# A change to a kernel

A Trainium2 kernel in Tile. Each change is traced through the code before it is run; then its result is given, and at the end why.

## The inputs

From the reference program:

~~~python
D_MODEL = 1024
BATCH = 1
SEQ = 512
DEPTH = 1
HEAD_DIM = 64
N_HEADS = D_MODEL // HEAD_DIM
SWA_Q_HEADS = 3 * N_HEADS // 8
NSA_Q_HEADS = SWA_Q_HEADS
FOX_HEADS = N_HEADS - SWA_Q_HEADS - NSA_Q_HEADS
KV_HEADS = 2
GQA_GROUP = SWA_Q_HEADS // KV_HEADS
Q_BLOCK = 128
SWA_WINDOW = 128
CMP_BLOCK = 32
CMP_STRIDE = 16
SEL_BLOCK = 64
SEL_TOP_N = 8
NSA_WINDOW = 512
SEL_Q_CHUNK = 32
SEL_FORCE = 1.0e4
FORGET_BIAS_INIT = 3.0
N_EXPERTS = 32
TOP_K = 4
D_EXPERT = D_MODEL
SWIGLU_LIMIT = 7.0
SWIGLU_ALPHA = 1.702
MOE_BLOCK = 128
LN_EPS = 1e-5
FOX_W = FOX_HEADS * HEAD_DIM
SWA_QW = SWA_Q_HEADS * HEAD_DIM
NSA_QW = NSA_Q_HEADS * HEAD_DIM
KV_W = KV_HEADS * HEAD_DIM
COL_SIZES = (FOX_W, FOX_W, FOX_W, FOX_HEADS,
             SWA_QW, KV_W, KV_W,
             NSA_QW, KV_W, KV_W, KV_W, KV_W, KV_W, KV_W, 3 * NSA_Q_HEADS)
N_IN_COLS = sum(COL_SIZES)
FOX_F_OFFSET = 3 * FOX_W
kernel_name = "hybrid_fox_swa_nsa_moe_deepnorm"
_drawn_inputs = setup_inputs
def setup_inputs(seed: int = 0) -> dict:
    key = jax.random.key(seed)
    ks = jax.random.split(key, 18)
    beta = (8.0 * DEPTH) ** -0.25
    L, D = DEPTH, D_MODEL
    def nrm(k, shape, scale):
        return scale * jax.random.normal(k, shape, jnp.float32)
    x = nrm(ks[0], (BATCH, SEQ, D), 1.0)
    w_in = nrm(ks[1], (L, D, N_IN_COLS), D ** -0.5)
    b_in = nrm(ks[2], (L, N_IN_COLS), 0.01).at[:, FOX_F_OFFSET:FOX_F_OFFSET + FOX_HEADS].add(FORGET_BIAS_INIT)
    sinks = nrm(ks[3], (L, SWA_Q_HEADS), 0.5)
    cmp_pe = nrm(ks[4], (L, 2, CMP_BLOCK, HEAD_DIM), 0.02)
    cmp_w1 = nrm(ks[5], (L, 2, CMP_BLOCK * HEAD_DIM, HEAD_DIM), (CMP_BLOCK * HEAD_DIM) ** -0.5)
    cmp_w2 = nrm(ks[6], (L, 2, HEAD_DIM, HEAD_DIM), HEAD_DIM ** -0.5)
    w_out = nrm(ks[7], (L, D, D), beta * D ** -0.5)
    ln1_g = 1.0 + nrm(ks[8], (L, D), 0.02)
    ln1_b = nrm(ks[9], (L, D), 0.02)
    router_w = nrm(ks[10], (L, D, N_EXPERTS), D ** -0.5)
    router_b = nrm(ks[11], (L, N_EXPERTS), 0.01)
    w_gate_up = nrm(ks[12], (L, N_EXPERTS, D, 2 * D_EXPERT), D ** -0.5)
    b_gate_up = nrm(ks[13], (L, N_EXPERTS, 2 * D_EXPERT), 0.01)
    w_down = nrm(ks[14], (L, N_EXPERTS, D_EXPERT, D), beta * D_EXPERT ** -0.5)
    b_down = nrm(ks[15], (L, N_EXPERTS, D), 0.01)
    ln2_g = 1.0 + nrm(ks[16], (L, D), 0.02)
    ln2_b = nrm(ks[17], (L, D), 0.02)
    return {"x": x, "w_in": w_in, "b_in": b_in, "sinks": sinks,
            "cmp_pe": cmp_pe, "cmp_w1": cmp_w1, "cmp_w2": cmp_w2, "w_out": w_out,
            "ln1_g": ln1_g, "ln1_b": ln1_b, "router_w": router_w, "router_b": router_b,
            "w_gate_up": w_gate_up, "b_gate_up": b_gate_up, "w_down": w_down,
            "b_down": b_down, "ln2_g": ln2_g, "ln2_b": ln2_b}
def setup_inputs(seed=0):
    import zlib
    import numpy as np
    out = dict(_drawn_inputs(seed))
    spreads = {}
    factors = {'sinks': 4.712,
     'cmp_pe': 8.0,
     'router_b': 3.604,
     'b_gate_up': 8.0,
     'b_down': 8.0,
     'ln2_g': 2.858,
     'ln2_b': 2.874}
    for name, (base, spread) in spreads.items():
        noise = np.random.default_rng([zlib.crc32(name.encode()), seed]).standard_normal(out[name].shape)
        drawn = base * np.exp(spread * noise) if base else spread * noise
        out[name] = jnp.asarray(drawn.astype(out[name].dtype))
    for name, factor in factors.items():
        out[name] = (out[name] * factor).astype(out[name].dtype)
    return out
~~~

## The kernel

This version passes the check below. Parts that the changes do not touch are left out, as marked.

~~~python
from contextlib import ExitStack
import concourse.bass as bass
import concourse.tile as tile
from concourse import mybir
from concourse._compat import with_exitstack
FT = mybir.dt.float32
I32 = mybir.dt.int32
BF = mybir.dt.bfloat16
FR = mybir.dt.float32r
U32 = mybir.dt.uint32
AF = mybir.ActivationFunctionType
OP = mybir.AluOpType
# ... lines 13 to 15 left out
P = 128
S = 512
D = 1024
NT = S // P
HD = 64
NC_CMP = 31
NE = 32
TOPK = 4
SL, NG, NQ = 32, 3, 4
CAP = SL * NG
G = 3 * NE
# ... lines 27 to 46 left out
def layer(ctx, tc, x, w_in, b_in, sinks, cmp_pe, cmp_w1, cmp_w2, w_out, ln1_g, ln1_b,
# ... lines 48 to 52 left out
    consts = ctx.enter_context(tc.tile_pool(name="consts", bufs=1))
    dpool = ctx.enter_context(tc.tile_pool(name="dpool", bufs=1, space=DRAM))
    x1d = dpool.tile([S * NQ, 256], FT, name="x1d")
    accd = dpool.tile([S * NQ, 256], FT, name="accd")
    chunks = []
    order = []
    for e in range(NE + 1):
        if e < NE:
            order += [("gu", e, k) for k in range(8)]
        if e > 0:
            order += [("dn", e - 1, n) for n in range(4)]
    wt = {}
    state = {"next": 0}
    def fetch(pool, pin=False):
        kind, e, k = order[state["next"]]
        t = pool.tile([P, 2, 1024], FT, name="wring", tag="wring")
        if kind == "gu":
# ... lines 70 to 79 left out
    def ring_pool(n):
        p = ctx.enter_context(tc.tile_pool(name=f"ring{len(slots)}", bufs=n, side="left", reuse_waits="tile"))
        slots.extend([p] * n)
    def x1_pool():
        p = ctx.enter_context(tc.tile_pool(name="x1p", bufs=1, side="left", reuse_waits="tile"))
        return (p.tile([P, NT, 1024], FT, name="x1all"), p.tile([G, 2048], BF, name="bpart"),
                p.tile([G, NE], BF, name="bsel"))
# ... lines 87 to 89 left out
    routing, x1all, bpart, bsel = attention(tc, locals())
    moe(ctx, tc, locals())
def attention(tc, env):
# ... lines 93 to 98 left out
    def pool(stack, name, bufs=1, **kw):
        return stack.enter_context(tc.tile_pool(name=name, bufs=bufs, side="right" if stack is right else "left",
# ... lines 101 to 107 left out
    psum = right.enter_context(tc.tile_pool(name="psum", bufs=2, space=PSUM))
    late = ExitStack()
    mix_n = late.enter_context(tc.tile_pool(name="mix_n", bufs=1, side="right", reuse_waits="tile"))
    wp = late.enter_context(tc.tile_pool(name="wp", bufs=3, side="right", reuse_waits="tile"))
    nsa = ExitStack()
    nsap = nsa.enter_context(tc.tile_pool(name="nsap", bufs=1, side="right", reuse_waits="tile"))
    proj = ExitStack()
    xp = proj.enter_context(tc.tile_pool(name="xp", bufs=1, side="left"))
    cmp_ = ExitStack()
    cp = cmp_.enter_context(tc.tile_pool(name="cmp", bufs=1, side="left"))
# ... lines 118 to 128 left out
    def load_piece(segs, k0=0, k1=8):
        n = sum(m for _, m in segs)
        raw = wp.tile([P, 1096], FT, name="raw", tag="raw", bufs=2)
        v = raw[:, :(k1 - k0) * n].rearrange("p (k c) -> p k c", c=n)
        o = 0
        for c0, m in segs:
            nc.sync.dma_start(v[:, :, o:o + m], win[:, k0:k1, c0:c0 + m])
            o += m
        return raw, n, k1 - k0
# ... lines 138 to 198 left out
    def proj_t(c0, row):
# ... lines 200 to 203 left out
        ps = psum.tile([P, S], FT, name="pjt", tag="pj")
        for q in ((0, 256), (256, S)) if row == R_NKC else ((0, S),):
            qs = slice(*q)
            for k in range(8):
                for n_, (a, b) in enumerate(((wh, xh), (wh, xl), (wl, xh))):
                    nc.tensor.matmul(ps[:, qs], a[:, k, :], b[:, k, qs], start=(k == 0 and n_ == 0),
                                     stop=(k == 7 and n_ == 2))
        t = work.tile([P, S], FT, name="q32", tag="q32", bufs=2)
        nc.scalar.activation(t, ps, AF.Identity, bias=bscl[:, row:row + 1], scale=scl[:, row:row + 1])
        return t
    HALF = [slice(0, HD), slice(HD, P)]
    def query_pair(c0, row, dst0, dst1, eng=nc.vector):
        t = proj_t(c0, row)
        for h, d in enumerate((dst0, dst1)):
# ... lines 218 to 220 left out
    def key_pair(c0, row, dst0, dst1, eng=nc.vector):
        t = proj_t(c0, row)
        for h, (dh, dl) in enumerate((dst0, dst1)):
# ... lines 224 to 228 left out
    def proj_v(segs, dst, bias):
        n = sum(m for _, m in segs)
        halves = [split_piece(load_piece(segs, 4 * a, 4 * a + 4)) for a in range(2)]
        for t in range(NT):
            ps = psum.tile([P, S], FT, name="pjv", tag="pj")
            for k in range(8):
                wh, wl = halves[k // 4]
                ts = slice(t * P, (t + 1) * P)
                for n_, (a, b) in enumerate(((xh, wh), (xh, wl), (xl, wh))):
                    nc.tensor.matmul(ps[:, :n], a[:, k, ts], b[:, k % 4, :], start=(k == 0 and n_ == 0),
                                     stop=(k == 7 and n_ == 2))
            nc.vector.tensor_add(dst[:, t, :], ps[:, :n], bias)
# ... lines 241 to 250 left out
    for u, (c0, row) in enumerate(((C_NKC, R_NKC), (C_NVC, R_NVC))):
# ... lines 252 to 254 left out
        w1c.append(w1t)
# ... lines 256 to 260 left out
        xs.append(x2)
# ... lines 262 to 278 left out
    for u in range(2):
        blk = cp.tile([P, 16, 2, NC_CMP], FT, name="blk", tag="c4", bufs=6)
        for h in range(2):
            src = xs[u][:, h]
            wnd = bass.AP(tensor=src.tensor, offset=src.offset, ap=[list(src.ap[0]), [2, 16], [16, NC_CMP]])
            (nc.gpsimd if h else nc.vector).tensor_tensor(blk[:, :, h, :], wnd,
                                                          peT[:, u, :, None].to_broadcast([P, 16, NC_CMP]), op=OP.add)
# ... lines 286 to 327 left out
    for a, m in ((0, 4), (1, 2)):
# ... lines 329 to 334 left out
        cst.append(t)
# ... lines 336 to 347 left out
    nc.vector.tensor_tensor(cmf, cmf, nmc[:, :, None].to_broadcast([P, 24, 32]), op=OP.subtract)
# ... lines 349 to 355 left out
    nc.vector.tensor_tensor(cmf, cmf, dnc.rearrange("p i h -> p (i h)")[:, :, None].to_broadcast([P, 24, 32]),
# ... lines 357 to 367 left out
    def scores(q, ks, i, k0, n, extra=None):
        ps = psum.tile([P, S], FT, name="sc", tag="sc", bufs=3)
        ops = [(q[:, i * P:(i + 1) * P], k[:, k0:k0 + n]) for k in ks] + ([extra] if extra else [])
        for n_, (a, b) in enumerate(ops):
            nc.tensor.matmul(ps[:, :n], a, b, start=(n_ == 0), stop=(n_ == len(ops) - 1))
        return ps
    def soft(ps, n, bias, slope, init, nm, den, pr=None):
        if pr is None:
            pr = work.tile([P, S], FT, name="pr", tag="pr", bufs=6)
        nc.vector.tensor_tensor_reduce(pr[:, :n], ps, bias, slope, init, OP.add, OP.min, nm)
        nc.scalar.activation(pr[:, :n], pr[:, :n], AF.Exp, bias=nm, scale=-1.0, accum_out=den)
        return pr
    def probs_t(pr, n, r, pool=False, more=None):
        if pool:
            nc.gpsimd.tensor_tensor(pr[:, :n], pr[:, :n], r.to_broadcast([P, n]), op=OP.mult)
# ... lines 383 to 387 left out
        if more is not None:
            sb = more.tile([P, S], FT, name="ptn", tag="ptn", bufs=PTN)
# ... lines 390 to 406 left out
    for i in range(NT):
        n = (i + 1) * P
        ot = psum.tile([P, S], FT, name="ot", tag="ot", bufs=1)
        for c in range(3):
# ... lines 411 to 413 left out
            for h in range(2):
                hh = 2 * c + h
                for b in range(2):
                    ps = scores(nq[hh], [k[hh // 3][:, b] for k in (nkh, nkl)], i, 0, n)
                    prs[h][b] = soft(ps[:, :n], n, bn[:, S - n:], NSA_SL[hh], 1e38, nm[:, h, b:b + 1],
# ... lines 419 to 439 left out
    fp = fox.enter_context(tc.tile_pool(name="fox", bufs=1, side="left", reuse_waits="tile"))
# ... lines 441 to 458 left out
    for h in range(4):
        for t in range(NT):
            nc.tensor.matmul(cps[32 * h:32 * (h + 1), t * P:], lf[:, t, h:h + 1].to_broadcast([P, 32]),
# ... lines 462 to 467 left out
    part = fp.tile([P, S], BF, name="cpart")
    dec = fp.tile([P, S], BF, name="dec")
    nc.vector.tensor_copy(part, cr)
    nc.gpsimd.tensor_tensor(cr, cr, part, op=OP.subtract)
    nc.vector.tensor_scalar(dec, part, sel[:, 0:1], None, op0=OP.mult)
    for j in (1, 2):
        part = fp.tile([P, S], BF, name="cpart")
        nc.vector.tensor_copy(part, cr)
        if j == 1:
            nc.gpsimd.tensor_tensor(cr, cr, part, op=OP.subtract)
        nc.vector.scalar_tensor_tensor(dec, part, sel[:, j:j + 1], dec, op0=OP.mult, op1=OP.add)
# ... lines 479 to 485 left out
    mix_fs = mixs.enter_context(tc.tile_pool(name="mix_fs", bufs=1, side="right", reuse_waits="tile"))
    mfh = mix_fs.tile([P, 5, S], FR, name="mfh")
    mfl = mix_fs.tile([P, 5, S], FR, name="mfl")
    for i in range(NT):
        n = (i + 1) * P
        ot = psum.tile([P, S], FT, name="ot", tag="ot", bufs=1)
        for c in range(2):
# ... lines 493 to 495 left out
            for h in range(2):
                hh = 2 * c + h
                r = slice(32 * hh, 32 * (hh + 1))
                ps = scores(fq[hh], fk[hh], i, 0, n, (routing.on[r, :], dec[r, :n]))
                prs.append(soft(ps[:, :n], n, mz[:, S - n:], 1.0, 1e38, nm[:, h:h + 1], den[:, h:h + 1]))
# ... lines 501 to 510 left out
    sp = swa.enter_context(tc.tile_pool(name="swa", bufs=1, side="right", reuse_waits="tile"))
# ... lines 512 to 518 left out
    nc.vector.tensor_scalar(bs, bd, float(P), BIG, op0=OP.is_ge, op1=OP.mult)
# ... lines 520 to 534 left out
    x1all, bpart, bsel = env["x1_pool"]()
    env["ring_pool"](NA[0])
    outq = []
    def load_out(q):
        cs = slice(q * 256, (q + 1) * 256)
        for a in range(2):
# ... lines 541 to 543 left out
            outq.append((raw, 256, 4))
# ... lines 545 to 547 left out
    for j, src in enumerate((env["ln1_g"], env["ln1_b"])):
# ... lines 549 to 554 left out
    for j, src in enumerate((env["ln1_g"], env["ln1_b"])):
        nc.sync.dma_start(gbr[8 * j:8 * j + 8, :], src.rearrange("o (k p) -> (o k) p", p=P))
    for i in range(NT):
        k0 = max(0, i - 1) * P
        n = (i + 1) * P - k0
        ot = psum.tile([P, S], FT, name="ot", tag="ot", bufs=1)
        for c in range(3):
# ... lines 562 to 564 left out
            for h in range(2):
                hh = 2 * c + h
                ps = scores(sq[hh], skt[hh // 3], i, k0, n)
                prs.append(soft(ps[:, :n], n, bs[:, 256 - n:], SWA_SL[hh], nsink[:, hh:hh + 1], nm[:, h:h + 1],
# ... lines 569 to 577 left out
            for j in range(nb):
                for h in range(2):
                    v0 = (2 * c + h) // 3 * HD
                    nc.tensor.matmul(ot[HALF[h], c * P:(c + 1) * P], sv[:, k0 // P + j, v0:v0 + HD],
                                     pts[h][:, j * P:(j + 1) * P], start=(j == 0), stop=(j == nb - 1))
        mix_out(ot, 3, mfh, mfl, 2, i)
    sel = rsm.tile([G, NE], FT, name="esel")
    nc.vector.tensor_reduce(sel, ident[:G, :G].rearrange("p (j e) -> p e j", j=3), AX.X, OP.add)
    nc.vector.tensor_copy(bsel, sel)
    for c in range(4):
# ... lines 588 to 591 left out
        nc.scalar.copy(bpart[:, cs], r[:G, :])
        nc.vector.tensor_tensor(r[:G, :], r[:G, :], bpart[:, cs], op=OP.subtract)
        for j in (1, 2):
            nc.scalar.copy(bpart[j * NE:(j + 1) * NE, cs], r[j * NE:(j + 1) * NE, :])
        j = slice(2 * NE, G)
        nc.vector.tensor_tensor(r[j, :], r[j, :], bpart[j, cs], op=OP.subtract)
        nc.scalar.copy(bpart[j, cs], r[j, :])
# ... lines 599 to 602 left out
    def fold():
# ... lines 604 to 607 left out
        for j in range(2):
            for k in range(8):
                nc.tensor.matmul(rps[:, j * NE:(j + 1) * NE], gbT[:, j, k:k + 1].to_broadcast([P, P]), rw[:, k, :],
# ... lines 611 to 613 left out
        nc.vector.tensor_tensor(rw, rw, gbT[:, 0, :, None].to_broadcast([P, 8, NE]), op=OP.mult)
    x1t = [[None, None] for _ in range(NT)]
    def turn(t, q):
        a, k0 = q // 2, q % 2 * 2
        if k0 == 0:
# ... lines 619 to 624 left out
        nc.scalar.copy(x1t[t][a][:, k0:k0 + 2], pt[:, :256].rearrange("p (k q) -> p k q", k=2))
    def router(t, rs):
# ... lines 627 to 632 left out
        routing.pick(small, work, psum, t, lg)
    NORM = ["pp", "vv", "pp", "vp"]
    def norm(t, mv, rs):
# ... lines 636 to 644 left out
        nc.sync.dma_start(env["x1d"].rearrange("(s c) d -> s (c d)", c=NQ)[t * P:(t + 1) * P, :], x1all[:, t, :])
# ... lines 646 to 650 left out
    def product(q, t, rows, first, last, ps, parts):
        ts = slice(t * P, (t + 1) * P)
        for r in rows:
            mh, ml, c = mix[r]
            wh, wl = parts[r // 4]
            for n_, (a, b) in enumerate(((mh, wh), (mh, wl), (ml, wh))):
                nc.tensor.matmul(ps, a[:, c, ts], b[:, r % 4, :], start=(first and r == rows[0] and n_ == 0),
                                 stop=(last and r == rows[-1] and n_ == 2), skip_group_check=True)
    def residual(q, t, ps):
        cs = slice(q * 256, (q + 1) * 256)
        nc.vector.scalar_tensor_tensor(x1all[:, t, cs], x1all[:, t, cs], ALPHA, ps, op0=OP.mult, op1=OP.add)
        nc.vector.bn_stats(st[:, t, q, :], x1all[:, t, cs])
    for q in range(4):
        parts = [split_piece(outq.pop(0)) for _ in range(2)]
# ... lines 665 to 671 left out
        if q < 3:
            pss = [psum.tile([P, 2, 256], FT, name="op", tag="pj") for _ in range(2)]
            halves = ([5, 6, 7, 4], [0, 1, 2, 3]) if q == 0 else ([4, 5, 6, 7], [0, 1, 2, 3])
            for n_, rows in enumerate(halves):
                for t in range(NT):
                    product(q, t, rows, n_ == 0 and t % 2 == 0, n_ == 1, pss[t // 2][:, t % 2], parts)
# ... lines 678 to 680 left out
        else:
# ... lines 682 to 691 left out
            for t in range(NT):
                ps = psum.tile([P, S], FT, name="op", tag="pj")
                product(q, t, list(range(8)), True, True, ps[:, :256], parts)
                residual(q, t, ps[:, :256])
# ... lines 696 to 706 left out
    return routing, x1all, bpart, bsel
class Routing:
    def __init__(self, tc, pool, dist):
# ... lines 710 to 712 left out
        self.msk = pool.tile([P, NT, NE], BF, name="msk")
        self.pos = pool.tile([P, NE, NT], FT, name="pos")
        self.val = pool.tile([P, NE, NT, 5], BF, name="val")
# ... lines 716 to 721 left out
        self.us = pool.tile([P, P], BF, name="us")
# ... lines 723 to 727 left out
        self.ix0 = pool.tile([P, 1, NG], I32, name="ix0")
        self.gw0 = pool.tile([P, 1, NG], FT, name="gw0")
        self.on = pool.tile([P, P], BF, name="on")
        nc.gpsimd.memset(self.on, 1.0)
        self.slot = pool.tile([P, NG * P], BF, name="slot")
        nc.gpsimd.iota(self.slot, pattern=[[SL, NG], [0, NQ], [1, SL]], base=0, channel_multiplier=0, **kw)
# ... lines 734 to 740 left out
        nc.vector.tensor_scalar(self.cm, self.cm, -float(NQ), None, op0=OP.add)
        self.big = pool.tile([P, 1], FT, name="big")
        nc.vector.tensor_scalar(self.big, pio, float(NQ * S), self.cm, op0=OP.add, op1=OP.subtract)
    def pick(self, small, work, psum, t, lg):
# ... lines 745 to 747 left out
        nc.vector.max(v8, lg)
        nc.vector.max_index(i8, v8, lg)
        idf = small.tile([P, TOPK], FT, name="idf", tag="idf")
        nc.vector.tensor_copy(idf, i8[:, :TOPK])
        oh = small.tile([P, NE, TOPK], FT, name="oh", tag="oh", bufs=2)
        nc.vector.tensor_tensor(oh, self.ie[:, :, None].to_broadcast([P, NE, TOPK]),
                                idf[:, None, :].to_broadcast([P, NE, TOPK]), op=OP.is_equal)
        mf = self.mf[:, t, :]
        nc.vector.tensor_reduce(mf, oh, AX.X, OP.add)
        nc.vector.tensor_copy(msk[:, t, :], mf)
        pp = psum.tile([P, 512], FT, name="pp", tag="sc", bufs=3)
        for u in range(t + 1):
            nc.tensor.matmul(pp[:, :NE], self.us if u == t else self.on, msk[:, u, :], start=(u == 0), stop=(u == t))
        val = self.val[:, :, t, :]
        nc.vector.tensor_scalar(val[:, :, 0], mf, self.tokp, None, op0=OP.mult)
        nc.scalar.activation(val[:, :, 1], mf, AF.Copy, scale=float(512 * t))
        nc.vector.tensor_copy(self.pos[:, :, t], pp[:, :NE])
        if t == 0:
            self.a0 = [work.tile([P, 2, NG * P], BF, name="a0", tag=tag, bufs=bufs) for tag, bufs in (("q32", 2), ("ptsb", 3))]
        self.places(self.a0[t // 2][:, t % 2:t % 2 + 1], self.pos[:, 0, t:t + 1])
        nm = small.tile([P, 1], FT, name="nmx", tag="nmx")
        nc.vector.tensor_scalar(nm, v8[:, 0:1], -1.0, None, op0=OP.mult)
        nc.scalar.activation(self.gd[:, t, :], lg, AF.Exp, bias=nm)
    def gates_of(self, pool, work):
        nc, gd = self.nc, self.gd
        gs = pool.tile([P, NT], FT, name="gs")
        r1 = work.tile([P, NT * NE], FT, name="r1", tag="q32", bufs=2).rearrange("p (t e) -> p t e", t=NT)
        part = [self.val[:, :, :, 2 + j].rearrange("p e t -> p t e") for j in range(3)]
        self.tc.keep_in_program_order(nc.vector.tensor_tensor(gd, gd, self.mf, op=OP.mult))
        nc.vector.tensor_reduce(gs, gd, AX.X, OP.add)
        nc.vector.reciprocal(gs, gs)
        nc.vector.tensor_tensor(gd, gd, gs[:, :, None].to_broadcast([P, NT, NE]), op=OP.mult)
        nc.vector.tensor_copy(part[0], gd)
        nc.vector.tensor_tensor(r1, gd, part[0], op=OP.subtract)
        nc.vector.tensor_copy(part[1], r1)
        nc.vector.tensor_tensor(part[2], r1, part[1], op=OP.subtract)
        self.collect(2, 3)
        nc.vector.tensor_copy(self.v0[:, 0, :, 2:], self.ip[:, :5 * NG].rearrange("p (g v) -> p g v", v=5)[:, :, 2:])
        self.gates(pool, self.v0, 1, self.gw0)
    def places(self, a, pos, pin=False):
        n = pos.shape[1]
        ins = self.nc.vector.tensor_tensor(a, self.slot[:, None, :].to_broadcast([P, n, NG * P]),
                                           pos[:, :, None].to_broadcast([P, n, NG * P]), op=OP.is_equal)
        if pin:
            self.tc.keep_in_program_order(ins)
        return a
    def listed(self, ip, o, a, val, c0=0, n=5):
        for g in range(NG):
            for t in range(NT):
                self.nc.tensor.matmul(ip[:, o + 5 * g + c0:o + 5 * g + c0 + n],
                                      a(t)[:, g * P:(g + 1) * P],
                                      val[:, t, c0:c0 + n], start=(t == 0), stop=(t == NT - 1))
    def collect(self, c0, n):
        self.listed(self.ip, 0, lambda t: self.a0[t // 2][:, t % 2], self.val[:, 0], c0, n)
    def first(self, pool, psum):
        self.ip = psum.tile([P, 512], FT, name="ip0", tag="ot", bufs=1)
        self.v0 = pool.tile([P, 1, NG, 5], FT, name="v0")
        self.collect(0, 2)
        self.nc.vector.tensor_copy(self.v0[:, 0, :, :2],
                                   self.ip[:, :5 * NG].rearrange("p (g v) -> p g v", v=5)[:, :, :2])
        self.rows(pool, self.v0, 1, self.ix0)
    def rows(self, pool, v, n, ix):
        nc = self.nc
        inv = pool.tile([P, n, NG], FT, name="inv", tag="inv")
        nc.vector.tensor_scalar(inv, v[:, :, :, 0], 0.0, self.big, op0=OP.is_equal, op1=OP.mult)
        nc.vector.scalar_tensor_tensor(inv, v[:, :, :, 0], self.cm, inv, op0=OP.add, op1=OP.add)
        nc.vector.tensor_add(ix, inv, v[:, :, :, 1])
    def gates(self, pool, v, n, gw):
        g = pool.tile([P, n, NG], FT, name="gsum", tag="inv")
        self.nc.vector.tensor_add(g, v[:, :, :, 4], v[:, :, :, 3])
        self.nc.vector.tensor_add(gw, g, v[:, :, :, 2])
def moe(ctx, tc, env):
    nc = tc.nc
    ident, routing, x1all = env["ident"], env["routing"], env["x1all"]
    x1d, accd, fetch, order, wt, state = (env[k] for k in ("x1d", "accd", "fetch", "order", "wt", "state"))
    slots, orow, bpart, bsel = env["slots"], env["orow"], env["bpart"], env["bsel"]
    b_gate_up, b_down, dpool = env["b_gate_up"], env["b_down"], env["dpool"]
    rt = ctx.enter_context(tc.tile_pool(name="rt", bufs=1, side="right", reuse_waits="tile"))
    mk = ctx.enter_context(tc.tile_pool(name="mk", bufs=2, side="right", reuse_waits="tile"))
    msm = ctx.enter_context(tc.tile_pool(name="msm", bufs=4, side="right", reuse_waits="tile"))
# ... lines 828 to 833 stand in the diff
    def loads():
        bd = [mk.tile([P, 6, P], FT, name="bd", tag="at").rearrange("p a b -> p (a b)") for _ in range(2)]
        for hf in range(2):
            for t in range(NT):
                tc.keep_in_program_order(nc.sync.dma_start(bd[hf][t * NE:(t + 1) * NE, :512],
                                                           b_down[0, :, hf * 512:(hf + 1) * 512]))
        return bd
    def start_sum(bd):
        gt = rt.tile([P, P], FT, name="gt")
        gp = pst.tile([P, 512], FT, name="gp", tag="tr")
        nc.tensor.transpose(gp[:, :P], routing.gd.rearrange("p t e -> p (t e)"), ident)
        nc.vector.tensor_copy(gt, gp[:, :P])
        for t in range(NT):
            r = slice(t * NE, (t + 1) * NE)
            for hf in range(2):
                sl = slice(hf * 512, (hf + 1) * 512)
                ps = pst.tile([P, 512], FT, name="ip", tag="tr")
                nc.tensor.matmul(ps, gt[r, :], bd[hf][r, :512], start=True, stop=True)
# ... lines 852 to 857 stand in the diff
        for t in range(NT):
            nc.tensor.matmul(cp[:, :NE], routing.on, routing.msk[:, t, :], start=(t == 0), stop=(t == NT - 1))
        nc.vector.tensor_copy(cnt, cp[:, :NE])
        nbf = rt.tile([P, NE + 1], FT, name="nbf")
        nc.vector.tensor_scalar(nbf[:, :NE], cnt, float(CAP), None, op0=OP.is_gt)
        cge = rt.tile([P, NE], FT, name="cge")
        for b in range(2, -(-S // CAP)):
            nc.vector.tensor_scalar(cge, cnt, float(CAP * b), None, op0=OP.is_gt)
# ... lines 866 to 871 stand in the diff
        n = next((b for b in bases if b > e0), NE) - e0
        ip = pst.tile([P, 512], FT, name="ixp", tag="tr")
        for e in range(n):
            a = mk.tile([P, NT, NG * P], BF, name="places", tag="places")
            routing.places(a, routing.pos[:, e0 + e], pin=e0 == 1)
            routing.listed(ip, e * 5 * NG, lambda t: a[:, t], routing.val[:, e0 + e])
        v = mk.tile([P, n, NG, 5], FT, name="ixv", tag="ixv")
        nc.vector.tensor_copy(v, ip[:, :n * 5 * NG].rearrange("p (e g v) -> p e g v", g=NG, v=5))
        ix = rt.tile([P, n, NG], I32, name="ix", tag="ix", bufs=3)
        gw = rt.tile([P, n, NG], FT, name="gw", tag="gw", bufs=3)
        routing.rows(msm, v, n, ix)
        routing.gates(msm, v, n, gw)
        for e in range(n):
            ixs[e0 + e] = [ix[:, e, g:g + 1] for g in range(NG)]
            gwt[e0 + e] = [gw[:, e, g:g + 1] for g in range(NG)]
    xgb = []
    for i in range(3):
        xb = rt.tile([P, 768], FT, name=f"xg{i}")
        nc.gpsimd.memset(xb, 0.0)
        xgb.append(xb)
    def gather(ix, i):
        xg = xgb[i % 3]
        for g in range(NG):
            nc.gpsimd.indirect_dma_start(out=xg[:, g * 256:(g + 1) * 256], out_offset=None, in_=x1d,
                                         in_offset=bass.IndirectOffsetOnAxis(ap=ix[g], axis=0),
                                         bounds_check=NQ * S - 1, oob_is_err=False)
        return xg
    def transposed(src, tag, bufs):
        dst = mk.tile([P, 6, P], FT, name=tag, tag=tag, bufs=bufs)
        for a, n in ((0, 4), (4, 2)):
            pt = pst.tile([P, 512], FT, name="tp", tag="tr")
            for u in range(n):
                nc.tensor.transpose(pt[:, u * P:(u + 1) * P], src[:, (a + u) * P:(a + u + 1) * P], ident)
            nc.scalar.copy(dst[:, a:a + n], pt[:, :n * P].rearrange("p (u q) -> p u q", q=P))
# ... lines 906 to 922 stand in the diff
        ga = mk.tile([P, 3, 256], FT, name="ga", tag="ga", bufs=1)
        nc.vector.tensor_scalar(ga, v[:, :, :, 0], 7.0, None, op0=OP.min)
        up = mk.tile([P, 3, 256], FT, name="up", tag="up", bufs=1)
        nc.vector.tensor_scalar(up, v[:, :, :, 1], 7.0, -7.0, op0=OP.min, op1=OP.max)
        sg = mk.tile([P, 3, 256], FT, name="sg", tag="sg", bufs=1)
        nc.scalar.activation(sg, ga, AF.Sigmoid, scale=1.702)
# ... lines 929 to 943 stand in the diff
            cs = slice(g * 256, (g + 1) * 256)
            nc.scalar.activation(y[:, cs], ya[:, g, :], AF.Copy, scale=gw[g])
            sc.append(nc.gpsimd.indirect_dma_start(out=accd, out_offset=bass.IndirectOffsetOnAxis(ap=ix[g], axis=0),
                                                   in_=y[:, cs], in_offset=None, bounds_check=NQ * S - 1,
                                                   oob_is_err=False, compute_op=OP.add))
        for a, b in ((0, 1), (0, 2), (1, 2)):
            tc.declare_no_dep(sc[b].ins, sc[a].ins, reason="a token is in an expert's list once")
    def ring(kind, e):
        def get(k):
            w = wt.pop((kind, e, k))
            fetch_next()
            return w
        return get
    xgs = {}
    def begin(e):
        if e in bases:
            plan(e)
        xgs[e] = gather(ixs[e], e)
    begin(0)
    begin(1)
    begin(2)
    for _ in range(MORE):
        fetch_next()
    nc.sync.dma_start(dpool.tile([1, 8], FT, name="markd"), xgs[0][0:1, 0:8])
    for _ in range(2):
        fetch_next(True)
    start = loads()
    while state["next"] < nring:
        fetch_next(True)
    hid = act(gate_up(transposed(xgs.pop(0), "xt", 1), ring("gu", 0), bsel[:, 0:1]))
# ... lines 974 to 995 stand in the diff
    nmax = -(-S // CAP) - 1
# ... lines 997 to 1006 stand in the diff
                                skip_runtime_bounds_check_because=why)
            with tc.For_i(0, nb):
                nc.vector.tensor_scalar(col, col, -float(CAP), None, op0=OP.add)
                ip = pst.tile([P, 512], FT, name="ixp", tag="tr")
# ... lines 1011 to 1020 stand in the diff
                def stream(src, view):
                    def get(k):
                        t = wm[k % 4]
                        nc.sync.dma_start(t, view(src, k))
                        return t
                    return get
                def gu_view(w, k):
                    return w[0, bass.ds(e, 1), k * P:(k + 1) * P, :].rearrange("o p (a c) -> (o p) a c", a=2)
                def dn_view(w, k):
                    return w[0, bass.ds(e, 1), k * 256:(k + 1) * 256, :].rearrange("o (a p) c -> p (o a) c", p=P)
                xg = gather(ixg, 0)
                hm = act(gate_up(transposed(xg, "xt", 1), stream(w_gate_up, gu_view), pick))
                down(transposed(hm, "at", 2), stream(w_down, dn_view), ixg, [gw[:, 0, g:g + 1] for g in range(NG)])
    av = accd.rearrange("(s c) d -> s (c d)", c=NQ)
    for t in range(NT):
        nc.sync.dma_start(x1all[:, t, :], av[t * P:(t + 1) * P, :])
    norms = []
    for t in range(NT):
        x1 = x1all[:, t, :]
        mv = msm.tile([P, 2], FT, name="mv", tag="mv")
        st = msm.tile([P, 2, 6], FT, name="bnst", tag="bnst")
        for a in range(2):
            nc.vector.bn_stats(st[:, a, :], x1[:, a * 512:(a + 1) * 512])
        nc.vector.bn_aggr(mv, st)
        rs = msm.tile([P, 2], FT, name="rs", tag="rs")
        nc.vector.tensor_scalar(rs[:, 0:1], mv[:, 1:2], EPS, None, op0=OP.add)
        nc.gpsimd.tensor_tensor(rs[:, 0:1], rs[:, 0:1], routing.mhalf, op=OP.pow)
        if "v" * 2 != NORM2[t]:
            nc.vector.scalar_tensor_tensor(rs[:, 1:2], mv[:, 0:1], -1.0, rs[:, 0:1], op0=OP.mult, op1=OP.mult)
        norms.append((mv, rs))
    for t, (mv, rs) in enumerate(norms):
        for a in range(2):
            cs = slice(a * 512, (a + 1) * 512)
            v = x1all[:, t, cs]
            if NORM2[t][a] == "v":
                nc.vector.scalar_tensor_tensor(v, v, mv[:, 0:1], g2[:, cs], op0=OP.subtract, op1=OP.mult)
                nc.vector.scalar_tensor_tensor(v, v, rs[:, 0:1], b2[:, cs], op0=OP.mult, op1=OP.add)
            else:
                nc.scalar.activation(v, v, AF.Identity, bias=rs[:, 1:2], scale=rs[:, 0:1])
                (nc.vector if NORM2[t][a] == "m" else nc.gpsimd).tensor_tensor(v, v, g2[:, cs], op=OP.mult)
                nc.gpsimd.tensor_tensor(v, v, b2[:, cs], op=OP.add)
            nc.sync.dma_start(orow[t * P:(t + 1) * P, cs], v)
_INS = ['x', 'w_in', 'b_in', 'sinks', 'cmp_pe', 'cmp_w1', 'cmp_w2', 'w_out', 'ln1_g', 'ln1_b', 'router_w',
        'router_b', 'w_gate_up', 'b_gate_up', 'w_down', 'b_down', 'ln2_g', 'ln2_b']
_OUTS = [((1, 512, 1024), 'float32')]
def kernel(**inputs):
    import numpy as _np
    import concourse.bacc as _bacc
    import concourse.tile as _tile
    from concourse import mybir as _mybir
    from concourse.bass_utils import run_bass_kernel_spmd as _run
    nc = _bacc.Bacc("TRN2", target_bir_lowering=False, num_devices=1)
    arrays, args = {}, []
    for name in _INS:
        a = _np.ascontiguousarray(inputs[name])
        arrays[f"in_{name}_dram"] = a
        args.append(nc.dram_tensor(f"in_{name}_dram", a.shape, _mybir.dt.from_np(a.dtype), kind="ExternalInput").ap())
    for i, (shape, dtype) in enumerate(_OUTS):
        dt = _mybir.dt.from_np(_np.dtype(dtype))
        args.append(nc.dram_tensor(f"out_{i}_dram", shape, dt, kind="ExternalOutput").ap())
    with _tile.TileContext(nc) as tc:
        layer(tc, *args)
    r = _run(nc, [arrays], core_ids=[0])
    return r.results[0]["out_0_dram"]
~~~

## The check

Each version is built for the chip and then run in the instruction-level simulator with its race detector on. The run must end, and the outputs must be finite and agree with the reference within bounds. A version can fail by a data race, a semaphore race, a deadlock, NaN or inf, wrong values, a read of memory that it has not written, or a refusal by the build. The simulator fills memory that was never written with NaN and refuses most reads of bytes that still belong to an earlier tile. Tile gives a tile its slot at its first write; tiles of one tag take their slots in the order in which the code first writes them, while other ready work may be reordered; a deadlock over slots is found when the kernel is built.

## Change 1, to the kernel above

~~~diff
--- before.py
+++ after.py
@@ -828,6 +828,8 @@
     psg = ctx.enter_context(tc.tile_pool(name="psg", bufs=1, space=PSUM))
     pst = ctx.enter_context(tc.tile_pool(name="pst", bufs=3, space=PSUM))
     nring = len(slots)
+    gups = psg.tile([P, NG, 512], FT, name="gu")
+    yaps = psg.tile([P, NQ, 256], FT, name="ya")
     def fetch_next(pin=False):
         if state["next"] < len(order):
             fetch(slots[state["next"] % nring], pin)
@@ -852,6 +854,7 @@
                 nc.vector.scalar_tensor_tensor(x1all[:, t, sl], x1all[:, t, sl], ALPHA, ps, op0=OP.mult, op1=OP.add)
             nc.sync.dma_start(accd.rearrange("(s c) d -> s (c d)", c=NQ)[t * P:(t + 1) * P, :], x1all[:, t, :])
     nbi = rt.tile([P, NE + 1], I32, name="nbi")
+    thr = rt.tile([P, NE], I32, name="thr")
     def count():
         cnt = rt.tile([P, NE], FT, name="cnt")
         cp = pst.tile([P, 512], FT, name="cp", tag="tr")
@@ -866,6 +869,7 @@
             nc.vector.tensor_add(nbf[:, :NE], nbf[:, :NE], cge)
         nc.vector.tensor_reduce(nbf[:, NE:], nbf[:, :NE], AX.X, OP.max)
         nc.vector.tensor_copy(nbi, nbf)
+        nc.vector.tensor_scalar(thr, cnt, float(2 * SL), None, op0=OP.is_gt)
     bases = [1] + list(range(2, NE, 2))
     ixs, gwt = ({0: [v[:, 0, g:g + 1] for g in range(NG)]} for v in (routing.ix0, routing.gw0))
     def plan(e0):
@@ -906,17 +910,39 @@
         return dst
     def listed(xt, k, g):
         return xt[:, 2 * g + k % 2, SL * (k // 2):SL * (k // 2 + 1)]
-    def gate_up(xt, weights, pick):
-        ps = psg.tile([P, NG, 512], FT, name="gu", tag="gu")
-        def column_tiles(lhs, w, start, stop):
-            for g in range(NG):
+    def third(e):
+        return nc.values_load(thr[0:1, e:e + 1], engines=[mybir.EngineType.PE], min_val=0, max_val=1,
+                              skip_runtime_bounds_check_because="the result of a comparison")
+    def groups(more, full, part):
+        full()
+        if more is None:
+            part()
+        else:
+            with tc.If(more > 0):
+                part()
+    def gate_up(xt, weights, pick, more=None):
+        ps = gups
+        def column_tiles(lhs, w, start, stop, gs):
+            for g in gs:
                 for c in range(NQ):
                     nc.tensor.matmul(ps[SL * c:SL * (c + 1), g, :], lhs(g), w[:, c * 512:(c + 1) * 512], start=start,
                                      stop=stop)
-        column_tiles(lambda g: pick.to_broadcast([G, SL]), bpart, True, False)
-        for k in range(8):
-            w = weights(k).rearrange("p a c -> p (a c)")
-            column_tiles(lambda g: listed(xt, k, g), w, False, k == 7)
+        def rows(ws, k0, gs):
+            if k0 == 0:
+                column_tiles(lambda g: pick.to_broadcast([G, SL]), bpart, True, False, gs)
+            for k, w in enumerate(ws, k0):
+                column_tiles(lambda g: listed(xt, k, g), w, False, k == 7, gs)
+        for k in range(0, 8, 2):
+            ws = []
+            def full():
+                for u in range(2):
+                    ws.append(weights(k + u).rearrange("p a c -> p (a c)"))
+                    rows_u(u)
+            def rows_u(u):
+                rows([ws[u]], k + u, range(2))
+            def part():
+                rows(ws, k, range(2, NG))
+            groups(more, full, part)
         return ps
     def act(ps):
         v = ps.rearrange("p g (f u) -> p g f u", u=2)
@@ -929,15 +955,18 @@
         nc.vector.tensor_mul(ga, ga, sg)
         nc.vector.scalar_tensor_tensor(ga, up, 1.0, ga, op0=OP.add, op1=OP.mult)
         return ga.rearrange("p g f -> p (g f)")
-    def down(at, weights, ix, gw):
-        ya = psg.tile([P, NQ, 256], FT, name="ya", tag="ya")
-        for k in range(8):
-            if k % 2 == 0:
-                w = weights(k // 2)
-            for g in range(NG):
-                for c in range(NQ):
-                    nc.tensor.matmul(ya[SL * c:SL * (c + 1), g, :], listed(at, k, g), w[:, k % 2, c * 256:(c + 1) * 256],
-                                     start=(k == 0 and g % 2 == 0), stop=(k == 7), skip_group_check=True)
+    def down(at, weights, ix, gw, more=None):
+        ya = yaps
+        def rows(w, k0, gs):
+            for k in (k0, k0 + 1):
+                for g in gs:
+                    for c in range(NQ):
+                        nc.tensor.matmul(ya[SL * c:SL * (c + 1), g, :], listed(at, k, g),
+                                         w[:, k % 2, c * 256:(c + 1) * 256], start=(k == 0 and g % 2 == 0),
+                                         stop=(k == 7), skip_group_check=True)
+        for k in range(0, 8, 2):
+            w = weights(k // 2)
+            groups(more, lambda: rows(w, k, range(2)), lambda: rows(w, k, range(2, NG)))
         y = mk.tile([P, 768], FT, name="y", tag="y", bufs=1)
         sc = []
         for g in range(NG):
@@ -974,22 +1003,24 @@
     start_sum(start)
     count()
     xt = transposed(xgs.pop(1), "xt", 1)
+    more = {}
     for e in range(1, NE + 1):
         at = transposed(hid, "at", 2)
         if e < NE:
             if e + 2 < NE:
                 begin(e + 2)
-            ps = gate_up(xt, ring("gu", e), bsel[:, e:e + 1])
+            more[e] = third(e)
+            ps = gate_up(xt, ring("gu", e), bsel[:, e:e + 1], more[e])
             if e + 1 < NE:
                 xt = transposed(xgs.pop(e + 1), "xt", 1)
-        down(at, ring("dn", e - 1), ixs[e - 1], gwt[e - 1])
+        down(at, ring("dn", e - 1), ixs[e - 1], gwt[e - 1], more.pop(e - 1, None))
         if e < NE:
             hid = act(ps)
     gb = slots[0].tile([P, 2, D], FT, name="gb2", tag="wring")
     for j, src in enumerate((env["ln2_g"], env["ln2_b"])):
         tc.keep_in_program_order(nc.sync.dma_start(gb[:, j], dram_ap(src, 0, [[0, P], [1, D]])))
     g2, b2 = gb[:, 0], gb[:, 1]
-    more = ctx.enter_context(tc.tile_pool(name="more", bufs=2))
+    extra = ctx.enter_context(tc.tile_pool(name="more", bufs=2))
     w_gate_up, w_down = env["w_gate_up"], env["w_down"]
     wm = [slots[-1].tile([P, 2, 1024], FT, name=f"wm{k}", tag="wring") for k in range(4)]
     why = "a count of blocks, at most ceil(S / CAP)"
@@ -997,10 +1028,10 @@
     some = nc.values_load(nbi[0:1, NE:NE + 1], min_val=0, max_val=nmax, skip_runtime_bounds_check_because=why)
     with tc.If(some > 0):
         with tc.For_i(0, NE) as e:
-            pick = more.tile([G, 1], BF, name="pick", bufs=1)
+            pick = extra.tile([G, 1], BF, name="pick", bufs=1)
             nc.vector.tensor_copy(pick, bsel[:, bass.ds(e, 1)])
-            col = more.tile([P, NT], FT, name="col", bufs=1)
-            cval = more.tile([P, NT, 5], BF, name="cval", bufs=1)
+            col = extra.tile([P, NT], FT, name="col", bufs=1)
+            cval = extra.tile([P, NT, 5], BF, name="cval", bufs=1)
             nc.vector.tensor_copy(col[:, None, :], routing.pos[:, bass.ds(e, 1), :])
             nc.vector.tensor_copy(cval[:, None], routing.val[:, bass.ds(e, 1), :, :])
             nb = nc.values_load(nbi[0:1, bass.ds(e, 1)], min_val=0, max_val=nmax,
@@ -1011,10 +1042,10 @@
                 a = mk.tile([P, NT, NG * P], BF, name="places", tag="places")
                 routing.places(a, col)
                 routing.listed(ip, 0, lambda t: a[:, t], cval)
-                v = more.tile([P, 1, NG, 5], FT, name="vm", bufs=1)
+                v = extra.tile([P, 1, NG, 5], FT, name="vm", bufs=1)
                 nc.vector.tensor_copy(v, ip[:, :5 * NG].rearrange("p (e g v) -> p e g v", g=NG, v=5))
-                ix = more.tile([P, 1, NG], I32, name="ixm", bufs=1)
-                gw = more.tile([P, 1, NG], FT, name="gwm", bufs=1)
+                ix = extra.tile([P, 1, NG], I32, name="ixm", bufs=1)
+                gw = extra.tile([P, 1, NG], FT, name="gwm", bufs=1)
                 routing.rows(msm, v, 1, ix)
                 routing.gates(msm, v, 1, gw)
                 ixg = [ix[:, 0, g:g + 1] for g in range(NG)]
~~~

### Trace

1. The hunks in order.
- Hunk 1: `gups` [P, 3, 512] fp32 and `yaps` [P, 4, 256] fp32 become two long-lived tiles of `psg` (bufs=1).
- Hunk 2: new SBUF tile `thr` [P, 32] I32 in `rt`.
- Hunk 3: `count()` writes `thr = (cnt > 64)` on VectorE.
- Hunk 4: `third(e)` loads `thr[0, e]` into a PE register; `groups` puts group 2 under `tc.If(more > 0)`; `gate_up` writes `gups`, in pairs of k.
- Hunk 5: `down` writes `yaps`, in pairs of k, group 2 conditional.
- Hunk 6: main loop loads `more[e]`, passes it to `gate_up(e)` and one trip later to `down(e)`; the pool variable is renamed `extra`.
- Hunks 7 and 8: rename only, pool name still "more".

2. PSUM space. `gups` is 3·512·4 = 6144 B, 3 banks. `yaps` is 4·256·4 = 4096 B, 2 banks. `pst` has tag "tr" with 3 slots, 3 banks. The total is 8 of 8, the same tags "gu" and "ya" as before. `thr` adds 128 B per partition, too small to need a sum.

3. Is `thr` legal and written before its first read? `tensor_scalar(thr, cnt, 64.0, op0=is_gt)` reads fp32 SBUF and writes I32 SBUF on VectorE, values 0 or 1. All 32 columns are written in `count()`, which is traced before the loop; the first `third(1)` follows it. The dependency is a plain read after write on one tile, which Tile tracks. Closed by the position of `count()`.

4. Meaning of the flag. `slot` holds g·32 + s, so group 2 covers places 64..95. With cnt ≤ 64 no token has a place there. For partitions where the token is not routed to e, `val` is zero in all five columns, so a match of `pos` adds nothing. In `rows`, `v[...,0] == 0` selects `self.big`, built from NQ·S, so the index lies beyond `bounds_check=NQ*S-1` and the scatter drops it; `gates` gives 0. Skipping group 2 therefore discards only rows that were dropped already.

5. Does the simulator meet unwritten or NaN PSUM in a skipped group? First `gate_up` (expert 0) is called as `gate_up(..., bsel[:, 0:1])` with `more=None`: all three groups written. First `down`, trip e=1, gets `more.pop(0, None)` = None: `ya` groups 0, 1, 2 written. From then on the same tiles persist, so `act(ps)` and `activation(y[:, cs], ya[:, g, :])` read bytes this tile has written. Column block 3 of `yaps` is never read, as g runs over NG = 3. The persistent tiles close this question.

6. Are the stale values finite? A skipped `gups[:, 2]` holds an earlier expert's pre-activations; `act` clamps at 7 and gives finite `hid`. The transposes mix nothing across groups: `listed(at, k, g)` takes index 2g + k%2, so groups 0 and 1 read only u = 0..3. Stale `ya[:, 2]` times gw = 0 is 0, sent out of bounds. No NaN arises.

7. Written-bits in `gate_up`. Each g has its own bank and each c its own quadrant. Pair k=0: `rows_u(0)` calls `rows([ws[0]], 0, range(2))`, bias with start, then k=0; `rows_u(1)` has k0=1, no bias. `part()` calls `rows(ws, 0, [2])`: bias with start, k=0, k=1. Pair k=2: no bias, k=2, 3 accumulate. Pair k=6: `k == 7` sets stop for all groups. The four If blocks test one register, so group 2 runs wholly or not at all. Each bank × quadrant sees one start, first.

8. Written-bits in `down`. Groups 0 and 1 share a bank, group 2 sits in the next. At k=0, g=0 starts and clears the bank on quadrant c; g=1 has no start and overwrites where bits are clear. The Trainium skill, "PSUM — Partial Sum Buffer", states this idiom holds when only the first matmul in the bank × quadrant has the flag and columns are disjoint: columns 0..255 and 256..511. Group 2 starts at k=0 since `g % 2 == 0`, and touches only its own bank. The lambdas are called inside the same trip, so `w` and `k` bind correctly.

9. Reuse of the persistent PSUM tiles. `hid = act(ps)` for e is traced before `gate_up(e+1)`; the ScalarE reads of `ya` precede the next `down`. These are write-after-read edges on one tile, as tracked by Tile. The new point is a write inside an If that only PE has a condition register for (`engines=[PE]`). The body holds matmuls alone: `weights(...)`, with its `fetch_next()` DMA, is called in `full()` or before `groups`. A skipped body skips its increments; how Tile accounts for that at the block's end is not printed and the Trainium skill does not say.

10. Could the weight ring deadlock? An If is scheduled as a unit, so its inputs must have slots beforehand. In `gate_up`, pair k holds two weight tiles until `part()` ends, and `get` traces two new fetches before that. The fetch traced at `get(k)` needs a slot of tag "wring"; its reader lies `nring` positions later, beyond the current If whenever nring ≥ 2. The five preloading calls and `wm` (4 tiles in `slots[-1]`) show a ring of at least 4. No tile is allocated inside a `tc.If(more > 0)` body, so no cycle through slots appears. The release of a weight tile now follows the If block; the ring sizes `NA` are left out.

11. Registers and program size. At most two `more` values are live: `more[e]` loaded before `gate_up(e)` while `more[e-1]` lasts until `down(e-1)`. The loads could be hoisted since `thr` is ready early; 31 loads on PE then raise register pressure, and the allocator is not printed. Blocks: 31·4 in `gate_up` and 31·4 in `down` (e−1 = 1..31), 248 in all. Last trip e=32: `more.pop(31)` is present, `gate_up` is not called.

12. Overflow path. Inside `If(some > 0)` and the two `For_i` loops, `gate_up` and `down` get `more=None` and run all groups. They now write tiles allocated outside the loop, as `xgb` and `wm` are written there too; each trip begins with start flags. With `stream`, pair k loads `wm[k % 4]` and `wm[(k+1) % 4]`, two distinct tiles, so `part()` reads both intact: k=0 uses 0, 1; k=2 uses 2, 3; k=4 uses 0, 1 after the earlier reads. The dict `more` and the pool `extra` no longer collide; every visible use was renamed.

13. Weighing. The printed lines show no wrong value, no unwritten read and no broken accumulation group. What remains open depends on unseen builder behaviour: a PE-only condition around many If blocks, register count, and semaphore accounting for skipped bodies, which would show as a refusal or a hang. None is shown by the code. The riskiest new access is the read of `gups[:, 2]` and `yaps[:, 2]` after a skipped group; it is closed by the unconditional first calls (`more=None` for expert 0, `more.pop(e - 1, None)` at e=1) on tiles that persist. The forecast is a pass, with a build refusal the next most likely outcome.

Verdict before the run: it passes the check (chance of passing: 62 in 100).

### Result

The version passed the check.

## Why change 1 passed

A near version read memory that it had not written, or went out of bounds:

~~~text
RuntimeError: Attempt to read data for psum tensor gu_5169 (id: 317) accessed memory that's potentially conflicting with
  - gu_4836 (line 922, id: 310)
~~~

From that version to this one:

~~~diff
--- before.py
+++ after.py
@@ -829,4 +829,6 @@
     pst = ctx.enter_context(tc.tile_pool(name="pst", bufs=3, space=PSUM))
     nring = len(slots)
+    gups = psg.tile([P, NG, 512], FT, name="gu")
+    yaps = psg.tile([P, NQ, 256], FT, name="ya")
     def fetch_next(pin=False):
         if state["next"] < len(order):
@@ -920,5 +922,5 @@
                 part()
     def gate_up(xt, weights, pick, more=None):
-        ps = psg.tile([P, NG, 512], FT, name="gu", tag="gu")
+        ps = gups
         def column_tiles(lhs, w, start, stop, gs):
             for g in gs:
@@ -955,5 +957,5 @@
         return ga.rearrange("p g f -> p (g f)")
     def down(at, weights, ix, gw, more=None):
-        ya = psg.tile([P, NQ, 256], FT, name="ya", tag="ya")
+        ya = yaps
         def rows(w, k0, gs):
             for k in (k0, k0 + 1):
~~~

The weak place is the read of group 2 after `tc.If(more > 0)` is skipped. `act(ps)` reads all three groups of `ps`, and `activation(y[:, cs], ya[:, g, :], ...)` reads g = 0..2, whatever `thr` says. The deciding rule comes from the check's description and the message: the simulator refuses most reads of bytes that still belong to an earlier tile.

The near version called `psg.tile(..., name="gu", tag="gu")` in every `gate_up`. For an expert with at most 64 tokens the new tile never wrote its third bank, so the read, likely the one in `act`, met an earlier tile's bytes: `gu_5169` against `gu_4836`. The original kernel had the same allocation, but there every call wrote all three groups first.

With `ps = gups` and `ya = yaps` there is one tile each. Expert 0 writes groups 0, 1 and 2 of both (block 3 of `yaps` is neither written nor read), since `gate_up` gets `more=None` and `more.pop(e - 1, None)` gives None at e = 1. Later stale values are finite, and their rows should fall beyond `bounds_check`.

The message names only `gu`. `act` for expert e is traced one trip before `down` for e, so `ya` likely had the same fault unreached; a version that changes only `gu` is not run. Behaviour on the chip is also not run.

The trace in hindsight. The forecast was right. Step 5 decided it: "The persistent tiles close this question"; the near version lacked those tiles.

Step 10 has a false count: "The five preloading calls". Three call sites are printed (`range(MORE)`, `range(2)`, the `while`), and `MORE` is not printed. The four `wm` tiles alone support its bound of 4. Step 2's sum of 8 banks stands.

Step 4 rested on left-out lines (`tokp`, `pio`, the first value of `cm`). Steps 9 to 11 rested on unseen builder behaviour and ring sizes. The result settles those doubts for the build and the simulator: 248 If blocks with a PE-only condition built and ran without a hang or register refusal.

To carry over. When a change puts some writes of a tile under a runtime `If` while its readers stay unconditional, check that the skipped bytes were already written by that same tile on an unconditional path. A tile allocated afresh per call leaves them owned by the earlier tile, and the simulator refuses most such reads.
